# A change to a kernel

A Trainium2 kernel in Tile. Each change is traced through the code before it is run; then its result is given, and at the end why.

## The inputs

From the reference program:

~~~python
D_MODEL = 2048
BATCH = 1
SEQ = 256
DEPTH = 1
GRID_W = 64
CTX_LEN = 256
EPS = 1e-6
MLA_HEADS = 8
MLA_Q_RANK = 512
MLA_KV_RANK = 512
MLA_NOPE = 128
MLA_ROPE = 64
MLA_V = 128
MLA_QK = MLA_NOPE + MLA_ROPE
MLA_SCALE = MLA_QK ** -0.5
ROPE_THETA = 10000.0
ATTN_BLOCK = 128
SGU_WIDTH = 512
SGU_GROUPS = 4
SGU_GROUP_DIM = SGU_WIDTH // SGU_GROUPS
SGU_CHUNK = 128
GLA_HEADS = 4
GLA_DK = 64
GLA_DV = 128
GLA_GATE_RANK = 16
GLA_GATE_NORM = 16.0
GLA_CHUNK = 64
MIX_WIDTH = MLA_HEADS * MLA_V + SGU_WIDTH + GLA_HEADS * GLA_DV
IN_SPLITS = (MLA_Q_RANK, MLA_KV_RANK, MLA_ROPE,
             SGU_WIDTH, SGU_WIDTH,
             GLA_HEADS * GLA_DK, GLA_HEADS * GLA_DK,
             GLA_HEADS * GLA_DV, GLA_HEADS * GLA_DV,
             GLA_GATE_RANK, GLA_GATE_RANK)
D_IN = sum(IN_SPLITS)
MOE_GROUPS = 4
MOE_PER_GROUP = 4
MOE_EXPERTS = MOE_GROUPS * MOE_PER_GROUP
MOE_TOPK = 2
D_EXPERT = 1024
kernel_name = 'hybrid_mla_sgu_gla_hmoe_dit'
~~~

The reference program's inputs, by name, type and shape:

~~~text
x: float32 [1, 256, 2048]
c: float32 [1, 2048]
ctx: float32 [1, 256, 2048]
c_ctx: float32 [2048]
norm1_g: float32 [1, 2048]
norm2_g: float32 [1, 2048]
ada_w: float32 [1, 2048, 12288]
ada_b: float32 [1, 12288]
w_in: float32 [1, 2048, 3680]
mla_q_norm: float32 [1, 512]
mla_w_uq: float32 [1, 512, 1536]
mla_kv_norm: float32 [1, 512]
mla_w_ukv: float32 [1, 512, 2048]
mla_q_gain: float32 [1, 192]
mla_k_gain: float32 [1, 192]
sgu_norm: float32 [1, 4, 128]
sgu_w: float32 [1, 4, 128, 128]
sgu_b: float32 [1, 4, 128]
gla_wg_f: float32 [1, 16, 256]
gla_bg_f: float32 [1, 256]
gla_wg_b: float32 [1, 16, 256]
gla_bg_b: float32 [1, 256]
gla_out_norm: float32 [1, 128]
w_out: float32 [1, 2048, 2048]
moe_w_group: float32 [1, 2048, 4]
moe_b_group: float32 [1, 4]
moe_w_expert: float32 [1, 2048, 16]
moe_b_expert: float32 [1, 16]
moe_w1: float32 [1, 16, 2048, 1024]
moe_w3: float32 [1, 16, 2048, 1024]
moe_w2: float32 [1, 16, 1024, 2048]
~~~

## The kernel

This version passes the check below. Parts that the changes do not touch are left out, as marked.

~~~python
import math
from contextlib import ExitStack, nullcontext
import numpy as np
import concourse.bass as bass
import concourse.tile as tile
from concourse import mybir
from concourse.masks import make_identity
F32 = mybir.dt.float32
F32R = mybir.dt.float32r
I32 = mybir.dt.int32
U8 = mybir.dt.uint8
AF = mybir.ActivationFunctionType
OP = mybir.AluOpType
AX = mybir.AxisListType
PSUM = bass.MemoryType.PSUM
D = 2048
KT = 16
SEQ = 256
EPS = 1e-6
HEADS = 8
NQ = 4
KQ = KT // NQ
# ... lines 23 to 67 left out
def merge(*lists):
    items = []
    for li, l in enumerate(lists):
        for i, f in enumerate(l):
            items.append(((i + 0.5) / len(l), li, i, f))
# ... lines 73 to 77 left out
def pairs(rows):
    return rows.rearrange("p (c q i) -> p c i q", q=128, i=2)
class Kern:
# ... lines 81 to 83 left out
        self.tc, self.nc, self.T, self.out = tc, tc.nc, T, out
        self.tables = None
        self.es = ExitStack()
    def pool(self, **kw):
        if kw.get("space") is None:
            kw["reuse_waits"] = "tile"
        return self.tc.tile_pool(**kw)
    def bank(self, tag, bufs, parts=128, cols=512):
        t = self.ps.tile([128, 512], F32, name="ps" + tag, tag="ps" + tag, bufs=bufs)
# ... lines 93 to 97 left out
    def C(self):
        return self.bank("C", 2)
    def split(self, hi, lo, src):
        self.nc.scalar.activation(hi, src, AF.Copy)
        self.nc.vector.tensor_tensor(lo, src, hi, op=OP.subtract)
    def split_scaled(self, hi, lo, src, col):
        c = self.col[:, col:col + 1]
        self.nc.scalar.activation(hi, src, AF.Copy, scale=c)
        self.nc.vector.scalar_tensor_tensor(lo, src, c, hi, op0=OP.mult, op1=OP.subtract)
    def exp(self, *a, **kw):
        with self.tc.issue_after(self.tables.ins) if self.tables else nullcontext():
            self.last_exp = self.nc.scalar.activation(*a, **kw)
    def rstd(self, pool, ssq, n, w, name):
# ... lines 111 to 116 left out
        self.exp(y, t, AF.Exp, scale=-0.5)
# ... lines 118 to 122 left out
    def part(self, src, cols, k0, nk, pools=None):
        nc = self.nc
        n = nk * sum(c[1] - c[0] for c in cols)
        raw = self.rawp.tile([128, 1024], F32, name="raw", tag="raw")
        hip, lop = pools or (self.hip, self.lop)
        hi = hip.tile([128, 1024], F32R, name="hi", tag="hi")
        lo = lop.tile([128, 1024], F32R, name="lo", tag="lo")
        v = lambda a: a[:, :n].rearrange("p (k c) -> p k c", k=nk)
        o = 0
        for c0, c1 in cols:
            self.last_load = nc.sync.dma_start(v(raw)[:, :, o:o + c1 - c0],
                              src[k0 * 128:(k0 + nk) * 128, c0:c1].rearrange("(k p) c -> p k c", p=128))
            o += c1 - c0
        self.split(hi[:, :n], lo[:, :n], raw[:, :n])
        return v(hi), v(lo)
    def stream(self, src, c0, c1, k0, nk, pools=None):
        per = max(1, 1024 // (c1 - c0))
        hs, ls = [], []
        for k in range(0, nk, per):
            n = min(per, nk - k)
            h, l = self.part(src, [(c0, c1)], k0 + k, n, pools)
            hs += [h[:, i] for i in range(n)]
            ls += [l[:, i] for i in range(n)]
        return hs, ls
    def setup(self):
        nc, tc, T = self.nc, self.tc, self.T
        P = self.es.enter_context
        self.cp = P(self.pool(name="const", bufs=1))
        self.ps = P(self.pool(name="ps", bufs=1, space=PSUM))
        self.cw_dram = P(self.pool(name="dram", bufs=1, space=bass.MemoryType.DRAM)).tile([128, 2, 16], F32, name="cw_dram")
        cp = self.cp
        self.ident = cp.tile([128, 128], F32, name="ident")
        make_identity(nc, self.ident)
        self.ones = cp.tile([128, 128], F32, name="ones")
        nc.gpsimd.memset(self.ones, 1.0)
        self.sc = cp.tile([128, 32], F32, name="sc")
        self.cw = cp.tile([128, 2, 16], F32, name="cw")
        self.mod2 = cp.tile([128, 2, KT], F32, name="mod2")
        nc.scalar.preload_act_table_set(LN_EXP_SET)
    def front_pools(self, es):
        P = es.enter_context
        tc = self.tc
        self.rawp = P(self.pool(name="raw", bufs=6))
        self.hip = P(self.pool(name="hi", bufs=3))
        self.lop = P(self.pool(name="lo", bufs=3))
        self.maccp = P(self.pool(name="macc", bufs=1))
        self.zB = P(self.pool(name="zB", bufs=1))
    def phase1(self):
        nc, tc, T = self.nc, self.tc, self.T
        zA = self.xz.tile([128, 2, D], F32, name="zA", tag="z").rearrange("p a c -> p (a c)")
        self.zxA = zA[:, :2 * X_A].rearrange("p (t c) -> p t c", t=2)
        self.swT = zA[:, 2 * X_A + 1152:2 * X_A + 1664].rearrange("p (g c) -> p g c", g=4)
        self.zcA = zA[:, 2 * X_A:2 * X_A + 1152].rearrange("p (t c) -> p t c", t=2)
        self.zxB = self.zB.tile([128, 2, ZB], F32, name="zxB", tag="zb")
        self.zR_guard = self.pool(name="zR", bufs=1, side="right")
        self.zR = self.zR_guard.__enter__()
        self.zxR = self.zR.tile([128, 2, ZO], F32, name="zxR")
        with ExitStack() as ph, ExitStack() as p1:
            zC = ph.enter_context(self.pool(name="zC", bufs=1, side="right"))
# ... lines 182 to 188 stand in the diff
            wrow = self.zxB[0:24, 0, 1024:1280]
            r256 = lambda a: a.rearrange("(k p) -> k p", p=256)
            r128 = lambda a: a.rearrange("(k p) -> k p", p=128)
            nc.sync.dma_start(crow[0:16], r128(T["c"][0]))
            nc.scalar.dma_start(crow[16:32], r128(T["c_ctx"]))
            self.xs = [self.hp.tile([128, 4, 1024], F32, name="xs0", tag="h3"), ip.tile([128, 4, 1024], F32, name="xs1")]
            self.h_new = lambda q: (ip if q == 0 else self.hp).tile([128, 2, KQ, 512], F32R, name=f"hT{q}", tag=f"h{q}")
            nc.scalar.dma_start(vrow[0:16], r128(T["norm1_g"][0]))
            nc.scalar.dma_start(vrow[16:48], r128(T["ada_b"][0, 0:4096]))
            nc.scalar.dma_start(vrow[48:52], r128(T["mla_q_norm"][0]))
            nc.scalar.dma_start(vrow[52:56], r128(T["mla_kv_norm"][0]))
            nc.scalar.dma_start(vrow[56:57], T["mla_q_gain"][0:1, 0:128])
# ... lines 201 to 203 left out
            nc.scalar.dma_start(wrow[8:24], r256(T["ada_b"][0, 3 * D:5 * D]))
            col = self.col = self.cp.tile([128, 139], F32, name="col")
            for row, n, parts in ((crow, 32, ((0, 0, 32),)), (vrow, 59, ((0, 32, 56), (56, 104, 2), (58, 138, 1)))):
                vps = self.B()
                nc.tensor.transpose(vps[:, :n], row, self.ident[:n, :n])
                for a, c0, m in parts:
                    nc.vector.tensor_copy(col[:, c0:c0 + m], vps[:, a:a + m])
            vps = self.B()
            for i in range(2):
                nc.tensor.transpose(vps[:, i * 24:(i + 1) * 24], wrow.rearrange("r (q i) -> r i q", i=2)[:, i], self.ident[:24, :24])
            for i in range(2):
                nc.vector.tensor_copy(col[:, 88:104].rearrange("p (c i) -> p i c", i=2)[:, i], vps[:, i * 24:i * 24 + 8])
                nc.vector.tensor_copy(col[:, 106:138].rearrange("p (c i) -> p i c", i=2)[:, i], vps[:, i * 24 + 8:i * 24 + 24])
            e = sp.tile([128, 32], F32, name="sil_e")
            nc.scalar.activation(e, self.col[:, 0:32], AF.Exp, scale=-1.0)
# ... lines 219 to 228 stand in the diff
                def f():
                    src = (T["x"] if i < 2 else T["ctx"])[0, (i % 2) * 128:(i % 2 + 1) * 128, :]
                    for u in range(2):
                        nc.sync.dma_start(self.xs[u][:, i], src[:, u * 1024:(u + 1) * 1024])
                    for u in range(2):
                        nc.scalar.activation(self.zxB[:, u, :1024], self.xs[u][:, i], AF.Square, accum_out=ssq[:, u, i:i + 1])
                return f
            def scale(u):
                def f():
                    if u == 0:
                        nc.vector.tensor_tensor(ssq[:, 0], ssq[:, 0], ssq[:, 1], op=OP.add)
                        self.r1 = self.rstd(sp, ssq[:, 0], D, 4, "rs1")
# ... lines 241 to 252 stand in the diff
                rest += merge(l, late) + p
                late = h
            weave(win[1:], rest + late)
            p1.close()
            with ExitStack() as pg:
                kp = pg.enter_context(self.pool(name="gk", bufs=1, side="right"))
                wp = pg.enter_context(self.pool(name="gw", bufs=1, side="right"))
                gla = self.gla_steps(kp, wp)
                w1, w2, w3 = ([f for c in self.CH[i] for f in self.w_in_steps(4, KT, c)] for i in range(3))
                for f in w1[:4]:
                    f()
                nq = len(self.w_in_steps(4, KT, self.CH[0][2]))
                gla[0]()
                consts = self.mixer_consts(wp)
                weave(w1[4:-nq], self.fills())
                consts()
                weave(w1[-nq:] + w2, gla[1:self.NG], self.fills())
                weave(w3, gla[self.NG:], self.fills(), [lambda: self.latents(wp)])
    def ada1(self, f0, nf):
# ... lines 272 to 328 stand in the diff
                full = self.sp.tile([128, 512], F32, name="hfull", bufs=2)
                md = st["md"]
                for v in range(2):
# ... lines 332 to 343 stand in the diff
          [([(1088, 1600)], ("zxB", ZU), None), ([(1600, 2112)], ("zxB", ZV), None), ([(3136, 3648)], ("zxB", ZR), None)]]
    def w_in_steps(self, k0, k1, chunk):
        nc = self.nc
        cols, xd, cd = chunk
        w = sum(c[1] - c[0] for c in cols)
        nt = 4 if cd else 2
        per = 4 if w <= 256 else (3 if w <= 341 else 2)
        acc = []
        def part(kk):
            def f():
                if kk == k0:
                    acc.extend(self.A() for _ in range(nt))
                n = min(per, k1 - kk)
                wh, wl = self.part(self.T["w_in"][0], cols, kk, n)
                for t in range(nt):
                    for p in range(3):
                        ww = wl if p == 2 else wh
                        for k in range(n):
                            q, j = divmod(kk + k, KQ)
                            xw = self.hT[q][1 if p == 1 else 0]
                            nc.tensor.matmul(acc[t][:, :w], xw[:, j, t * 128:(t + 1) * 128], ww[:, k],
                                             start=(kk == k0 and p == 0 and k == 0),
                                             stop=(kk + n == k1 and p == 2 and k == n - 1))
                    if kk + n == k1:
                        name, c = xd if t < 2 else cd
                        dst = getattr(self, name)[:, t % 2, c:c + w]
                        if k0 == 0:
                            nc.scalar.activation(dst, acc[t][:, :w], AF.Copy)
# ... lines 372 to 374 left out
        return [part(kk) for kk in range(k0, k1, per)]
    def ada2_steps(self, sec, acc_fn, fin, bias):
        nc = self.nc
        T = self.T
        st = {}
        def step(h, k):
            def f():
                c0 = sec * D + h * 1024
                if k == 0:
                    st["acc"] = acc_fn(h)
                raw = self.rawp.tile([128, 1024], F32, name="raw", tag="raw")
                nc.sync.dma_start(raw, T["ada_w"][0, k * 128:(k + 1) * 128, c0:c0 + 1024])
                a = st["acc"]
                if k == 0 and not bias:
                    i = nc.vector.tensor_scalar(a, raw, self.sc[:, k:k + 1], None, op0=OP.mult)
                else:
                    i = nc.vector.scalar_tensor_tensor(a, raw, self.sc[:, k:k + 1], a, op0=OP.mult, op1=OP.add)
                if k == KT - 1:
                    fin(a, h)
            return f
        return [step(h, k) for h in range(2) for k in range(KT)]
    def row_fin(self, acc, h, bank=None):
        nc = self.nc
        for j in range(2):
# ... lines 399 to 401 left out
            nc.scalar.activation(acc[:, s], a, AF.Copy)
    def col_fin(self, which):
        def f(acc, h):
            nc = self.nc
            a = self.B()
            for k in range(8):
                nc.tensor.matmul(a[:, k:k + 1], pairs(acc)[:, k // 2, k % 2], self.ones[:, 0:1], start=True, stop=True,
                                 skip_group_check=True)
            s = slice(8 * h, 8 * h + 8)
            m = self.mod2[:, which, s]
            c0 = 106 + 16 * which + 8 * h
            nc.vector.tensor_tensor(m, a[:, :8], self.col[:, c0:c0 + 8], op=OP.add)
# ... lines 414 to 416 left out
    def bias_row(self, pool, name, sec):
        r = pool.tile([128, D], F32, name=name)
        self.nc.gpsimd.memset(r, 0.0)
        self.nc.gpsimd.dma_start(r[0:1], self.T["ada_b"][0:1, sec * D:(sec + 1) * D])
        return r
    def make_fills(self):
        def row(name):
            return lambda h: getattr(self, name)[:, h * 1024:(h + 1) * 1024]
        acc = lambda h: self.maccp.tile([128, 1024], F32, name="macc", tag="macc")
# ... lines 426 to 430 left out
        self.fill = [[steps.pop(0) for _ in range(n)] for n in self.PLAN] + [steps]
# ... lines 432 to 435 left out
    def mixer_consts(self, wp):
        nc = self.nc
        T = self.T
# ... lines 439 to 448 left out
        def turn():
            tp = self.B()
            for g in range(4):
                nc.tensor.transpose(tp[:, g * 128:(g + 1) * 128], sw[:, g], self.ident)
            nc.vector.tensor_copy(self.swT.rearrange("p a b -> p (a b)"), tp)
            bt = self.B()
            nc.tensor.transpose(bt[:, :4], sb, self.ident[:4, :4])
# ... lines 456 to 462 left out
    def sgu_steps(self, kp, wp):
# ... lines 464 to 466 left out
        def acts():
            z = [self.zxB[:, t, ZU:ZU + 1024] for t in range(2)], [self.zxB[:, t, ZR:ZR + 512] for t in range(2)]
            last = self.last_exp
            for zs, fn in zip(z, (AF.Gelu_apprx_tanh, AF.Silu)):
                for zz in zs:
                    with self.tc.issue_after(last.ins):
                        last = nc.scalar.activation(zz, zz, fn)
            with self.tc.issue_after(last.ins):
                self.tables = nc.scalar.preload_act_table_set(LN_EXP_SET)
        def norm():
# ... lines 477 to 482 left out
            for i in range(8):
                nc.scalar.activation(z[i], z[i], AF.Copy, scale=r[:, i:i + 1])
# ... lines 485 to 487 left out
        def gate(g):
            def f():
                p = self.C()
# ... lines 491 to 497 left out
    def to_mix(self, kt, z, c0, col=None):
        tp = self.B()
        for t in range(2):
            self.nc.tensor.transpose(tp[:, t * 128:(t + 1) * 128], z[:, t, c0:c0 + 128], self.ident)
        self.mix_put(kt, tp[:, :256], col)
    def mix_put(self, kt, ps, col=None):
        hi, lo = (a[:, kt % 8] for a in self.mix[kt // 8])
        if col is None:
            self.split(hi, lo, ps)
        else:
            self.split_scaled(hi, lo, ps, col)
    def gla_steps(self, kp, wp):
        nc = self.nc
        T = self.T
        st = {}
        Q0, K0, V0, G0 = ZQ, ZK, ZL, ZG
        def prep():
# ... lines 515 to 526 left out
            nc.gpsimd.tensor_copy(sel[:, LV], self.ident)
            wg = kp.tile([33, 4, 2, 64], F32, name="wg")
            nc.gpsimd.memset(wg, 0.0)
            for d, (w, b) in enumerate((("gla_wg_f", "gla_bg_f"), ("gla_wg_b", "gla_bg_b"))):
# ... lines 531 to 533 left out
            st["S"] = [kp.tile([128, 4, 128], F32, name=f"S{i}") for i in range(2)]
        def low_rank():
# ... lines 536 to 539 left out
            for t in range(2):
                nc.tensor.transpose(tp[:32, t * 128:(t + 1) * 128], self.zxR[:, t, G0:G0 + 32], self.ident)
                nc.tensor.transpose(tp[:32, (2 + t) * 128:(3 + t) * 128], self.zcB[:, t, CG:CG + 32], self.ident)
            nc.vector.tensor_copy(zg[:32, 1:], tp[:32])
            st.update(zg=zg)
        def logsig(out, ps, n):
            a = wp.tile([128, 512], F32, name="ls_a", tag="s2", bufs=2)
            nc.scalar.activation(a[:, :n], ps, AF.Abs)
            self.exp(a[:, :n], a[:, :n], AF.Exp, scale=-1.0)
            self.exp(a[:, :n], a[:, :n], AF.Ln, bias=1.0)
            nc.vector.scalar_tensor_tensor(out, ps, 0.0, a[:, :n], op0=OP.min, op1=OP.subtract)
        wgf = lambda: st["wg"].rearrange("p h d e -> p (h d e)")
        def gates(t):
            p = self.C()
# ... lines 554 to 557 left out
        def kstate(t, g, k, extra):
            p = self.C()
            p4 = p.rearrange("p (h d e) -> p h d e", h=4, d=2)
            ke = wp.tile([128, 4, 2, 64], F32, name="ke")
            for d in range(2):
                seq = [(st["tri"][:, 2 + d], g)]
                if extra is not None and extra[0] == d:
                    seq.append((self.ones, extra[1]))
                for i, (m, gg) in enumerate(seq):
                    nc.tensor.matmul(p4[:, :, d], m, gg[:, :, d], start=(i == 0), stop=(i == len(seq) - 1),
                                     skip_group_check=True)
            self.exp(ke.rearrange("p h d e -> p (h d e)"), p, AF.Exp, scale=1.0 / 16)
# ... lines 570 to 573 left out
        def ctx_state():
            g = [gates(2), gates(3)]
            S = [st["S"][i].rearrange("p h e -> p (h e)") for i in range(2)]
            for t in range(2):
                ke = kstate(2 + t, g[t], self.zcB[:, t, CK:CK + 256], (t, g[1 - t]))
                p = self.B()
                for h in range(4):
                    nc.tensor.matmul(p[:, h * 128:(h + 1) * 128], ke[:, h].rearrange("p d e -> p (d e)"),
                                     self.zcB[:, t, CL + h * 128:CL + (h + 1) * 128], start=True, stop=True,
                                     skip_group_check=True)
                if t == 0:
                    nc.scalar.activation(S[0], p, AF.Copy)
                else:
                    nc.vector.tensor_tensor(S[0], S[0], p, op=OP.add)
                    nc.scalar.activation(S[1], S[0], AF.Copy)
        def states():
            for t in range(2):
                g = st["g", t] = gates(t)
                tt = self.B()
                for h in range(4):
                    nc.tensor.matmul(tt[:, h:h + 1], g[:, h].rearrange("p d e -> p (d e)"), self.ones[:, 0:1],
                                     start=True, stop=True, skip_group_check=True)
                tot = wp.tile([128, 4], F32, name="tot", bufs=2)
                self.exp(tot, tt[:, :4], AF.Exp, scale=1.0 / 16)
                ke = kstate(t, g, self.zxR[:, t, K0:K0 + 256], None)
                p = self.B()
                for h in range(4):
                    nc.tensor.matmul(p[:, h * 128:(h + 1) * 128], ke[:, h].rearrange("p d e -> p (d e)"),
                                     self.zxB[:, t, V0 + h * 128:V0 + (h + 1) * 128], start=True, stop=True, skip_group_check=True)
# ... lines 603 to 607 left out
        def tile_in(t):
            def f():
                g = st["g", t]
                p = self.C()
                nc.tensor.matmul(p, st["zg"][:, t * 128:(t + 1) * 128], wgf(), start=True, stop=True)
                gs = wp.tile([128, 4, 2, 64], F32, name="gs", tag="s2", bufs=2)
                logsig(gs.rearrange("p h d e -> p (h d e)"), p, 512)
                nc.scalar.activation(gs[:, :, 0], g[:, :, 0], AF.Copy)
# ... lines 616 to 618 left out
                self.split(fl(gh), fl(gl), gs.rearrange("p h d e -> p (h d e)"))
                st["gs", t] = gh, gl
                pb = self.C()
                p4 = pb.rearrange("p (h d e) -> p h d e", h=4, d=2)
                for d in range(2):
                    nc.tensor.matmul(p4[:, :, d], st["tri"][:, d], g[:, :, d], start=True, stop=True, skip_group_check=True)
                qe = wp.tile([128, 4, 2, 64], F32, name="qe", tag="s2", bufs=2)
                self.exp(qe.rearrange("p h d e -> p (h d e)"), pb, AF.Exp, scale=1.0 / 16)
# ... lines 627 to 631 left out
                for h in range(4):
                    nc.tensor.transpose(tp[:, h * 128:(h + 1) * 128], qe[:, h].rearrange("p d e -> p (d e)"), self.ident)
                qeT = wp.tile([128, 4, 128], F32, name="qeT")
                nc.scalar.activation(fl(qeT), tp, AF.Copy)
                st["qeT", t] = qeT
                for nm, c0 in (("k2", K0), ("q2", Q0)):
                    z = self.zxR[:, t, c0:c0 + 256].rearrange("p (h e) -> p h e", h=4)
                    d2 = wp.tile([128, 4, 2, 64], F32, name="dup", tag="s2", bufs=2)
                    for d in range(2):
                        nc.scalar.activation(d2[:, :, d], z, AF.Copy)
                    tp = self.B()
                    for h in range(4):
                        nc.tensor.transpose(tp[:, h * 128:(h + 1) * 128], d2[:, h].rearrange("p d e -> p (d e)"), self.ident)
                    r = wp.tile([128, 4, 128], F32, name=nm)
                    nc.scalar.activation(fl(r), tp, AF.Copy)
                    st[nm, t] = r
            return f
        def intra(t, h):
            def f():
                gs, k2, q2 = st["gs", t], st["k2", t][:, h], st["q2", t][:, h]
                if h == 0:
                    st["at"] = wp.tile([128, 4, 128], F32, name="at")
# ... lines 654 to 657 left out
                for c0, c1 in ((0, 512), (512, 896)):
                    e = self.C()
                    nc.tensor.matmul(e[:, :c1 - c0], gs[0][:, h], lev[:, c0:c1], start=True, stop=False)
                    nc.tensor.matmul(e[:, :c1 - c0], gs[1][:, h], lev[:, c0:c1], start=False, stop=True)
                    self.exp(Wf[:, c0:c1], e[:, :c1 - c0], AF.Exp, scale=1.0 / 16)
                qw = wp.tile([128, LV, 128], F32, name="qw")
                nc.vector.tensor_tensor(qw, W, st["qm"], op=OP.mult)
                nc.vector.tensor_tensor(qw, qw, q2[:, None, :].to_broadcast([128, LV, 128]), op=OP.mult)
                nc.vector.tensor_tensor(W, W, k2[:, None, :].to_broadcast([128, LV, 128]), op=OP.mult)
                for half in range(2):
                    a = self.C()
                    for i in range(4):
                        l = half * 4 + i
                        kk, qq = (W[:, l], qw[:, l]) if l < LV else (k2, q2)
                        nc.tensor.matmul(a[:, i * 128:(i + 1) * 128], kk, qq, start=True, stop=True, skip_group_check=True)
                    for i in range(4):
                        l = half * 4 + i
                        if l == 0:
                            nc.scalar.activation(at[:, h], a[:, 0:128], AF.Copy)
                        else:
                            nc.vector.copy_predicated(at[:, h], st["sel"][:, l], a[:, i * 128:(i + 1) * 128])
                if h == 3:
                    o = self.B()
                    S = st["S"][t]
                    for hh in range(4):
                        oo = o[:, hh * 128:(hh + 1) * 128]
                        nc.tensor.matmul(oo, at[:, hh], self.zxB[:, t, V0 + hh * 128:V0 + (hh + 1) * 128],
                                         start=True, stop=False, skip_group_check=True)
                        nc.tensor.matmul(oo, st["qeT", t][:, hh], S[:, hh], start=False, stop=True, skip_group_check=True)
                    nc.scalar.activation(self.zxR[:, t, Q0:Q0 + 512], o, AF.Copy)
            return f
        return [prep, low_rank, ctx_state, states] + [f for t in range(2) for f in [tile_in(t)] + [intra(t, h) for h in range(4)]]
    def gla_fin(self, wp):
        nc = self.nc
        def fin(t):
            def f():
# ... lines 694 to 699 left out
                for h in range(4):
                    oh = o[:, h * 128:(h + 1) * 128]
                    nc.scalar.activation(oh, oh, AF.Copy, scale=r[:, h:h + 1])
# ... lines 703 to 705 left out
    def latents(self, wp):
# ... lines 707 to 711 left out
        for i, z in enumerate(src):
            scr = wp.tile([128, 512], F32, name="l_scr", tag="s2", bufs=2)
            nc.scalar.activation(scr, z, AF.Square, accum_out=ssq[:, i:i + 1])
        r = self.rstd(wp, ssq, 512, 6, "l_r")
        for i, z in enumerate(src):
            nc.vector.tensor_scalar(z, z, r[:, i:i + 1], None, op0=OP.mult)
    def mla_steps(self, lp, wp):
        nc = self.nc
        T = self.T
        st = {}
        def prep():
# ... lines 723 to 734 left out
            nc.vector.tensor_tensor(kr, kr, gk[:, None, :].to_broadcast([128, 4, 64]), op=OP.mult)
# ... lines 736 to 738 left out
        def turn(nm, k):
            zs, c0, n = {"cq": (self.lat[:2], 80, 256), "ckv": (self.lat[2:], 84, 512)}[nm]
            def f():
# ... lines 742 to 744 left out
                for i, z in enumerate(zs):
                    nc.tensor.transpose(tp[:, i * 128:(i + 1) * 128], z[:, k * 128:(k + 1) * 128], self.ident)
                hi, lo = st[nm]
                self.split_scaled(hi[:, k], lo[:, k], tp[:, :n], c0 + k)
            return f
        def rot(pe, cs, n):
# ... lines 751 to 754 left out
            for u in range(2):
                nc.vector.tensor_tensor(bv[:, :, :, u], pv[:, :, :, 1 - u], sv[:, :, :, u].to_broadcast([128, n, 2, 16]), op=OP.mult)
            nc.vector.tensor_tensor(pe, pe, cs[:, 0:1].to_broadcast([128, n, 64]), op=OP.mult)
            nc.vector.tensor_tensor(pe, pe, b, op=OP.add)
        def queries(j):
            def mm():
                wh, wl = self.stream(T["mla_w_uq"][0], j * 384, (j + 1) * 384, 0, 4)
                hi, lo = st["cq"]
                ssq = wp.tile([128, 2, 2], F32, name="q_ssq", bufs=2)
                qg = wp.tile([128, 2, 2, 192], F32, name="qg")
                for t in range(2):
                    a = self.A()
                    i = 0
                    for xw, ww in ((hi, wh), (lo, wh), (hi, wl)):
# ... lines 769 to 772 left out
                    nc.scalar.activation(qg[:, t], av, AF.Copy)
# ... lines 774 to 777 left out
            def post():
# ... lines 779 to 786 left out
                for h in range(2):
                    for t in range(2):
                        o = h * 256 + t * 128
                        nc.tensor.transpose(tp[:, o:o + 128], qg[:, t, h, 0:128], self.ident)
                nc.scalar.activation(qT.rearrange("p h t -> p (h t)"), tp, AF.Copy, scale=self.col[:, 104:105])
# ... lines 792 to 795 left out
                for t in range(2):
                    nc.tensor.transpose(tp[:, t * 128:(t + 1) * 128], pe[:, t].rearrange("p h e -> p (h e)"), self.ident)
                nc.scalar.activation(qp, tp[:, :256], AF.Copy)
                st["qT", j], st["qp", j] = qT, qp
            return mm, post
        def keys(j):
            def mm():
                wh, wl = self.stream(T["mla_w_ukv"][0], j * 512, (j + 1) * 512, 0, 4)
                hi, lo = st["ckv"]
# ... lines 805 to 807 left out
                for t in range(4):
                    a = self.A()
                    i = 0
                    for xw, ww in ((hi, wh), (lo, wh), (hi, wl)):
# ... lines 812 to 815 left out
                    nc.scalar.activation(kn[:, t], av[:, :, 0], AF.Copy)
                    nc.scalar.activation(vv[:, t], av[:, :, 1], AF.Copy)
# ... lines 818 to 821 left out
            def post():
                kn, vv, ssq = st.pop(("k", j))
                nc.vector.tensor_tensor(ssq, ssq, st["pe_ssq"][:, :, None].to_broadcast([128, 4, 2]), op=OP.add)
                r = self.rstd(wp, ssq.rearrange("p t h -> p (t h)"), 192, 8, "k_r")
                k8 = kn.rearrange("p t h e -> p (t h) e")
                nc.vector.tensor_tensor(k8, k8, r[:, :, None].to_broadcast([128, 8, 128]), op=OP.mult)
                kpe = wp.tile([128, 4, 2, 64], F32, name="kpe")
                nc.vector.tensor_tensor(kpe, st["kr"][:, :, None, :].to_broadcast([128, 4, 2, 64]),
                                        r.rearrange("p (t h) -> p t h", t=4)[:, :, :, None].to_broadcast([128, 4, 2, 64]), op=OP.mult)
                kT = wp.tile([128, 2, 512], F32, name="kT", bufs=2)
                for h in range(2):
                    tp = self.B()
                    for t in range(4):
                        nc.tensor.transpose(tp[:, t * 128:(t + 1) * 128], kn[:, t, h], self.ident)
                    nc.scalar.activation(kT[:, h], tp, AF.Copy, scale=self.col[:, 105:106])
                kp = wp.tile([128, 512], F32, name="kp", bufs=2)
                tp = self.B()
                for t in range(4):
                    nc.tensor.transpose(tp[:, t * 128:(t + 1) * 128], kpe[:, t].rearrange("p h e -> p (h e)"), self.ident)
                nc.scalar.activation(kp, tp, AF.Copy)
                st["kT", j], st["kp", j], st["v", j] = kT, kp, vv
            return mm, post
        def attend(j, h):
            def f():
# ... lines 846 to 848 left out
                for t in range(2):
                    ts = slice(t * 128, (t + 1) * 128)
                    s = self.C()
# ... lines 852 to 858 left out
                    self.exp(p, s, AF.Exp, scale=r, bias=mx[:, 1:2], accum_out=mx[:, 2:3])
                    nc.vector.reciprocal(mx[:, 0:1], mx[:, 2:3])
                    nc.scalar.activation(p, p, AF.Copy, scale=mx[:, 0:1])
                    tp = self.B()
                    for k in range(4):
                        nc.tensor.transpose(tp[:, k * 128:(k + 1) * 128], p[:, k * 128:(k + 1) * 128], self.ident)
                    nc.scalar.activation(PT[:, :, ts], tp.rearrange("p (k q) -> p k q", k=4), AF.Copy)
# ... lines 866 to 872 left out
    def phase3(self):
        with ExitStack() as p3:
            lp = p3.enter_context(self.pool(name="lp", bufs=1, side="right"))
            wp = p3.enter_context(self.pool(name="lw", bufs=1, side="right"))
# ... lines 877 to 880 left out
            side = sgu[1:] + self.gla_fin(wp) + mx + my
# ... lines 882 to 884 left out
            weave([qs[0][0]] + tk + [qs[0][1], prep, ks[0][0], ks[0][1]], side, self.fills())
            self.x1 = self.xz.tile([128, 2, D], F32, name="x1", tag="z")
# ... lines 887 to 892 left out
    def out_part(self, j, half, c):
        nc = self.nc
        def f():
# ... lines 896 to 898 left out
            wh, wl = self.part(self.T["w_out"][0], [(j * 512, (j + 1) * 512)], half * 8 + c * 2, 2)
            hi, lo = self.mix[half]
            for t in range(2):
                for p, (xw, ww) in enumerate(((hi, wh), (lo, wh), (hi, wl))):
# ... lines 903 to 906 left out
    def out_first(self, j):
        return lambda: [self.nc.scalar.activation(self.x1[:, t, j * 512:(j + 1) * 512], self.oacc[j, 1][t], AF.Copy) for t in range(2)]
    def phase4(self, wp, kp, keep):
        nc = self.nc
        T = self.T
# ... lines 912 to 930 left out
        def load(j):
            def f():
                old[j] = self.rawp.tile([128, 1024], F32, name="raw", tag="raw").rearrange("p (t c) -> p t c", t=2)
                nc.sync.dma_start(old[j], T["x"][0, :, j * 512:(j + 1) * 512].rearrange("(t p) c -> p t c", p=128))
            return f
# ... lines 936 to 940 left out
        def rows(j):
            cs = slice(j * 512, (j + 1) * 512)
            for t in range(2):
                z, a = x1[:, t, cs], self.oacc[j, 0][t]
                if j < 3:
                    TT(z, a, z, op=OP.add)
                    TT(z, z, self.gate1[:, cs], op=OP.mult)
                    TT(z, z, old[j][:, t], op=OP.add)
                else:
                    g = wp.tile([128, 512], F32, name="wo_t", tag="t2", bufs=3)
                    TT(g, a, self.gate1[:, cs], op=OP.mult)
                    TT(z, z, g, op=OP.add)
            xT = []
            for t in range(2):
                scr = wp.tile([128, 512], F32, name="wo_s", tag="t2", bufs=3)
                nc.scalar.activation(scr, x1[:, t, cs], AF.Square, accum_out=ssq[:, t, j:j + 1])
                tp = self.C()
                for k in range(4):
                    nc.tensor.transpose(tp[:, k * 128:(k + 1) * 128], pairs(x1[:, t, cs])[:, k // 2, k % 2], self.ident)
                xT.append(wp.tile([128, 4, 128], F32, name="x1T", bufs=2))
                nc.scalar.activation(xT[t].rearrange("p a b -> p (a b)"), tp, AF.Copy)
            return xT
# ... lines 963 to 989 left out
        last = [self.out_part(3, 0, c) for c in range(4)]
# ... lines 991 to 995 left out
        s2 = kp.tile([128, 2], F32, name="x1_s2")
        nc.vector.tensor_reduce(s2, ssq, axis=AX.X, op=OP.add)
# ... lines 998 to 1015 left out
        self.earlier = keep.tile([128, 4, 4], F32, name="earlier")
        nc.gpsimd.iota(self.earlier, pattern=[[1, 4], [-1, 4]], base=0, channel_multiplier=0, allow_small_or_imprecise_dtypes=True)
        nc.vector.tensor_scalar(self.earlier, self.earlier, 0.0, None, op0=OP.is_gt)
        self.onesr = keep.tile([128, 128], F32R, name="onesr")
        nc.gpsimd.tensor_copy(self.onesr, self.ones)
        self.before = keep.tile([128, 128], F32R, name="before")
    def route(self, lg, kp, keep):
# ... lines 1023 to 1034 left out
        one = new([2, 5, 4], "one")
        nc.vector.tensor_scalar(one, rank, 0.0, None, op0=OP.is_equal)
# ... lines 1037 to 1052 left out
        two = new([2, 5, 4], "two")
        nc.vector.tensor_scalar(two, rank, 1.0, None, op0=OP.is_equal)
        TT(d, two, one, op=OP.subtract)
# ... lines 1056 to 1072 left out
        for t in range(2):
            cw = self.cw[:, t].rearrange("p (g e) -> p g e", g=4)
# ... lines 1075 to 1094 left out
    def up_rows(self, w, ex, c):
        raw = self.chunk().rearrange("p (i f) -> p i f", i=2)
        self.fetch(raw, self.T[w][0, ex, c * 256:(c + 1) * 256, :].rearrange("(p i) f -> p i f", i=2))
        return raw
    def down_rows(self, ex, f):
        raw = self.chunk()
        self.fetch(raw, self.T["moe_w2"][0, ex, f * 128:(f + 1) * 128, :])
        return raw
    def down_cols(self, ex, f, c0, n):
        raw = self.chunk().rearrange("p (a c) -> p a c", a=2)
# ... lines 1105 to 1108 left out
    def moe(self, keep, es):
        nc, tc, T = self.nc, self.tc, self.T
# ... lines 1111 to 1114 left out
        self.mraw.append((4, P(self.pool(name="mraw2", bufs=4))))
        slots, tid, none = self.slots, self.tid, self.none
        TT = nc.vector.tensor_tensor
        st, scat = {}, []
# ... lines 1119 to 1126 left out
        def gather(g, k4):
# ... lines 1128 to 1130 left out
            for k2 in range(2):
                p = self.B()
                for i in range(2):
# ... lines 1134 to 1138 left out
                    act_op(st["xT", g][:, k].rearrange("p e s -> p (e s)"), pi, AF.Identity,
                           scale=self.mod2[:, 1, k:k + 1], bias=self.mod2[:, 0, k:k + 1])
        def marks(g):
            S = st["S"] = wp.tile([128, 2, 4, 2, CAP], F32, name="S")
# ... lines 1143 to 1148 left out
        def places(g):
# ... lines 1150 to 1167 left out
            for j in range(4):
                st["idx"].append(wp.tile([128, 1], I32, name=f"idx{j}"))
# ... lines 1170 to 1177 left out
        def up(x, cs):
# ... lines 1179 to 1181 left out
            for c in cs:
                raws = [self.ahead.pop(0) if self.ahead else self.up_rows(w, x, c) for w in ("moe_w1", "moe_w3")]
# ... lines 1184 to 1206 left out
        def down(x):
            Z = st["Z"] = [self.A() for _ in range(4)]
            st["zs"] = wp.tile([128, D], F32, name="zs")
            for f in range(0, 8, 2):
                raws = [self.down_rows(x, f + a) for a in range(2)]
# ... lines 1212 to 1216 left out
        def down_last(x):
            Z = st["Z"] = [self.A() for _ in range(4)]
            st["zs"] = wp.tile([128, D], F32, name="zs")
            for half in range(2):
                for f in range(0, 8, 2):
                    raw = self.down_cols(x, f, half * 1024, 512 if half and f == 6 else 1024)
# ... lines 1223 to 1272 left out
    def dense(self):
        nc, tc, T = self.nc, self.tc, self.T
        x1 = self.x1
        fl = nc.values_load(self.flag[0:1, 0:1], min_val=0, max_val=1)
        with tc.If(fl > 0), ExitStack() as es:
# ... lines 1278 to 1280 left out
            hT = kp.tile([128, KT, SEQ], F32, name="d_hT")
            Y = kp.tile([128, 2, D], F32, name="d_Y")
            for t in range(2):
# ... lines 1284 to 1286 left out
                for k in range(KT):
                    tp = self.B()
                    nc.tensor.transpose(tp[:, :128], pairs(xr)[:, k // 2, k % 2], self.ident)
                    nc.scalar.activation(hT[:, k, t * 128:(t + 1) * 128], tp[:, :128], AF.Identity,
                                         scale=self.mod2[:, 1, k:k + 1], bias=self.mod2[:, 0, k:k + 1])
            with tc.For_i(0, 16, 1) as e:
                cw = wp.tile([128, 2, 1], F32, name="d_cw")
# ... lines 1294 to 1362 left out
    arrays, T = {}, {}
    for n, a in feed.items():
        arrays[f"in_{n}_dram"] = a
        T[n] = nc.dram_tensor(f"in_{n}_dram", a.shape, mybir.dt.from_np(a.dtype), kind="ExternalInput").ap()
# ... lines 1367 to 1371 left out
~~~

## The check

Each version is built for the chip and then run in the instruction-level simulator with its race detector on. The run must end, and the outputs must be finite and agree with the reference within bounds. A version can fail by a data race, a semaphore race, a deadlock, NaN or inf, wrong values, a read of memory that it has not written, or a refusal by the build. The simulator fills memory that was never written with NaN and refuses most reads of bytes that still belong to an earlier tile. Tile gives a tile its slot at its first write; tiles of one tag take their slots in the order in which the code first writes them, while other ready work may be reordered; a deadlock over slots is found when the kernel is built. The race detector takes semaphore waits and drains, with what follows from them, as order. Queue order serves between TensorE's matmuls and transposes, except in the row-tile case below; on another engine it does not order a compute instruction's write after an earlier compute instruction's read, whatever the distance. It also counts as data races, when nothing orders them, two engines on one PSUM bank and 32-partition quadrant, reads included; two matmuls from different row tiles of one tiling mode into one bank and quadrant; and two Pool instructions in which different Q7 cores both read or both write the same 16 partitions, the cores being counted from each operand's start partition. A wait on an engine's compute instruction covers its earlier compute instructions. Most reads of SBUF or PSUM bytes last written under another tensor's name are refused, padding included.

## Change 1, to the kernel above

~~~diff
--- before.py
+++ after.py
@@ -182,7 +182,7 @@
             self.zcB = zC.tile([128, 2, CB], F32, name="zcB")
             self.hp = ph.enter_context(self.pool(name="hT", bufs=1, side="right"))
             ip = p1.enter_context(self.pool(name="in", bufs=1, side="right"))
-            self.adap = [p1.enter_context(self.pool(name=n, bufs=2, side="right")) for n in ("ahi", "alo")]
+            self.adap = p1.enter_context(self.pool(name="araw", bufs=4, side="right"))
             sp = self.sp = p1.enter_context(self.pool(name="st", bufs=1, side="right"))
             crow = ip.tile([32, 128], F32, name="crow")
             vrow = ip.tile([59, 128], F32, name="vrow")
@@ -219,10 +219,6 @@
             nc.vector.tensor_scalar(e, e, 1.0, None, op0=OP.add)
             nc.vector.reciprocal(e, e)
             nc.vector.tensor_tensor(self.sc, e, self.col[:, 0:32], op=OP.mult)
-            self.c4 = self.cp.tile([128, KT, 2, 2], F32R, name="c4")
-            scv = self.sc.rearrange("p (v k) -> p k v", v=2)
-            nc.scalar.activation(self.c4[:, :, :, 0], scv, AF.Copy)
-            nc.vector.tensor_tensor(self.c4[:, :, :, 1], scv, self.c4[:, :, :, 0], op=OP.subtract)
             self.hT = {}
             ssq = sp.tile([128, 2, 4], F32, name="ssq")
             def rows(i):
@@ -241,12 +237,12 @@
                     for i in range(4):
                         nc.vector.tensor_scalar(self.xs[u][:, i], self.xs[u][:, i], self.r1[:, i:i + 1], None, op0=OP.mult)
                 return f
-            units = [self.ada1(*u) for u in ((0, 2), (2, 2), (4, 4), (8, 4), (12, 4))]
+            units = [self.ada1(*u) for u in ((0, 2), (2, 2), (4, 4), (8, 8))]
             (l0, p0, h0), (l1, p1_, h1) = units[:2]
             chunks = [c for l in self.CH for c in l]
             chunks = [chunks[1], chunks[0]] + chunks[2:]
             win = [f for c in chunks for f in self.w_in_steps(0, 4, c)]
-            for f in [rows(i) for i in range(4)] + l0[:2] + [scale(0)] + l0[2:] + p0 + h0 + win[:1] + l1 + p1_ + h1 + [scale(1)]:
+            for f in [rows(i) for i in range(4)] + l0[:1] + [scale(0)] + l0[1:] + p0 + h0 + win[:1] + l1 + p1_ + h1 + [scale(1)]:
                 f()
             rest, late = [], []
             for l, p, h in units[2:]:
@@ -272,57 +268,60 @@
         nc = self.nc
         T = self.T
         st = {}
-        cw = nf * 128
-        q, j0 = divmod(f0, KQ)
-        whole = (f0 == 0, False)
-        rows = [2 if w else 4 for w in whole]
+        cw = min(nf * 128, 512)
+        nb = nf * 128 // cw
+        per = 1024 // (cw * nb)
         scv = self.sc.rearrange("p (v k) -> p k v", v=2)
-        def load(sec, k0):
+        place = lambda sec, b: (sec, 64 * b) if nb == 2 else (0, 64 * sec)
+        def load(k0):
             def f():
                 if k0 == 0:
-                    st[sec] = self.C()
-                c0 = sec * D + f0 * 128
-                if whole[sec]:
-                    raw = self.rawp.tile([128, 4, cw], F32, name="raw", tag="raw")
-                    nc.sync.dma_start(raw, T["ada_w"][0, k0 * 128:(k0 + 4) * 128, c0:c0 + cw].rearrange("(k p) c -> p k c", p=128))
-                    for k in range(4):
-                        nc.tensor.matmul(st[sec][:2, :cw], scv[:, k0 + k], raw[:, k], start=(k0 + k == 0), stop=(k0 + k == KT - 1))
-                    return
-                h, l = self.stream(T["ada_w"][0], c0, c0 + cw, k0, 4, self.adap)
-                for part, w in enumerate((h, l)):
-                    for k in range(4):
-                        nc.tensor.matmul(st[sec][:4, :cw], self.c4[:, k0 + k].rearrange("p a b -> p (a b)"),
-                                         w[k], start=(k0 + k == 0 and part == 0),
-                                         stop=(k0 + k == KT - 1 and part == 1))
+                    st["ps"] = [self.C() for _ in range(nb)]
+                raws = []
+                for sec in (1, 0):
+                    raw = self.adap.tile([128, per, nb * cw], F32, name="araw", tag="araw")
+                    c0 = sec * D + f0 * 128
+                    self.last_load = nc.sync.dma_start(raw, T["ada_w"][0, k0 * 128:(k0 + per) * 128, c0:c0 + nb * cw].rearrange("(k p) c -> p k c", p=128))
+                    raws.append((sec, raw))
+                todo = [(k, sec, b, raw) for k in range(per) for sec, raw in raws for b in range(nb)]
+                last = None
+                for k, sec, b, raw in todo:
+                    i, o = place(sec, b)
+                    with self.tc.issue_after(last.ins) if last else nullcontext():
+                        last = nc.tensor.matmul(st["ps"][i][o:o + 2, :cw], scv[:, k0 + k], raw[:, k, b * cw:(b + 1) * cw],
+                                                start=(k0 + k == 0), stop=(k0 + k == KT - 1), skip_group_check=True)
             return f
         def copies():
-            s4 = self.maccp.tile([128, 1024], F32, name="macc", tag="macc")
-            st["s4"] = [s4[:rows[i], i * cw:(i + 1) * cw] for i in range(2)]
+            st["s2"] = {}
+            s2 = self.maccp.tile([128, 1024], F32, name="macc", tag="macc")[:66].rearrange("p (i c) -> p i c", i=2)
             for sec in range(2):
-                nc.scalar.activation(st["s4"][sec], st[sec][:rows[sec], :cw], AF.Copy)
+                for b in range(nb):
+                    i, o = place(sec, b)
+                    st["s2"][sec, b] = s2[o:o + 2, i, :cw]
+                    nc.scalar.activation(st["s2"][sec, b], st["ps"][i][o:o + 2, :cw], AF.Copy)
         def cols():
             cps = self.B()
-            md = self.sp.tile([128, 2, KQ, 2], F32, name="md", bufs=2)[:, :, :nf]
+            md = self.sp.tile([128, 2, 8, 2], F32, name="md", bufs=2)[:, :, :nf]
             for sec in range(2):
-                n = rows[sec]
                 for j in range(nf):
-                    o = sec * 16 + j * n
-                    nc.tensor.transpose(cps[:, o:o + n], st["s4"][sec][:, j * 128:(j + 1) * 128], self.ident[:n, :n])
-                cv = cps[:, sec * 16:sec * 16 + nf * n].rearrange("p (k v a) -> p k v a", k=nf, v=2)
+                    c = sec * 16 + j * 2
+                    b, jj = divmod(j * 128, cw)
+                    o = place(sec, b)[1]
+                    nc.tensor.transpose(cps[:, c:c + 2], st["s2"][sec, b][:, jj:jj + 128], self.ident[o:o + 2, o:o + 2])
+                cv = cps[:, sec * 16:sec * 16 + nf * 2].rearrange("p (k v) -> p k v", v=2)
                 b = self.col[:, 48 + 16 * sec + f0:48 + 16 * sec + f0 + nf]
-                nc.vector.tensor_tensor(md[:, sec], cv[:, :, :, 0], b[:, :, None].to_broadcast([128, nf, 2]), op=OP.add)
-                if not whole[sec]:
-                    nc.vector.tensor_tensor(md[:, sec], md[:, sec], cv[:, :, :, 1], op=OP.add)
+                nc.vector.tensor_tensor(md[:, sec], cv, b[:, :, None].to_broadcast([128, nf, 2]), op=OP.add)
             g = self.col[:, 32 + f0:32 + f0 + nf]
             nc.vector.scalar_tensor_tensor(md[:, 1], md[:, 1], 1.0, g[:, :, None].to_broadcast([128, nf, 2]),
                                            op0=OP.add, op1=OP.mult)
             st["md"] = md
-            if j0 == 0:
-                h = self.h_new(q)
-                self.hT[q] = (h[:, 0], h[:, 1])
         def hcol(j):
             def f():
                 k = f0 + j
+                q, kq = divmod(k, KQ)
+                if kq == 0:
+                    h = self.h_new(q)
+                    self.hT[q] = (h[:, 0], h[:, 1])
                 tp = self.B()
                 for i in range(4):
                     nc.tensor.transpose(tp[:, i * 128:(i + 1) * 128], self.xs[k // 8][:, i, k % 8 * 128:(k % 8 + 1) * 128], self.ident)
@@ -332,12 +331,9 @@
                     nc.scalar.activation(full[:, v * 256:(v + 1) * 256], tp[:, v * 256:(v + 1) * 256], AF.Identity,
                                          scale=md[:, 1, j, v:v + 1], bias=md[:, 0, j, v:v + 1])
                 hi, lo = self.hT[q]
-                self.split(hi[:, j0 + j], lo[:, j0 + j], full)
+                self.split(hi[:, kq], lo[:, kq], full)
             return f
-        out = []
-        for k0 in range(0, KT, 4):
-            out += [load(1, k0), load(0, k0)]
-        return out, [copies, cols], [hcol(j) for j in range(nf)]
+        return [load(k0) for k0 in range(0, KT, per)], [copies, cols], [hcol(j) for j in range(nf)]
     CH = [[([(2368, 2624), (3648, 3680)], ("zxR", ZK), ("zcB", CK)), ([(2624, 3136)], ("zxB", ZL), ("zcB", CL)),
            ([(2112, 2368)], ("zxR", ZQ), None)],
           [([(0, 512)], ("zxA", 0), None), ([(512, 800)], ("zxA", 512), ("zcA", 0)), ([(800, 1088)], ("zxA", 800), ("zcA", 288))],
~~~

### Trace

1. The hunks, in order.
- a. `adap` becomes one pool `araw` of 4 slots, in place of `ahi` and `alo` of 2 each.
- b. `c4` (F32R) and its two writers are removed.
- c. The units become (0,2), (2,2), (4,4), (8,8); `scale(0)` moves after `l0[:1]`.
- d. `load`: new `cw`, `nb`, `per`, `place`; both sections in one step; fp32 matmuls into tag `psC` at partitions 0 and 64, chained by `issue_after`.
- e. `copies`: `macc` is viewed as `[:66]` by 2 by 512.
- f. `cols`: `md` grows to [128,2,8,2]; transposes read `s2` at partition `o` with `ident[o:o + 2, o:o + 2]` into one `psB` bank.
- g. `h_new` moves into `hcol`, indexed by `divmod(k, KQ)`.

2. Shapes. nf=2 gives cw=256, nb=1, per=4, four loads. nf=4 gives cw=512, nb=1, per=2, eight loads. nf=8 gives cw=512, nb=2, per=1, sixteen loads. Each `araw` tile holds 1024 fp32, 4 KiB per partition. Four slots make 16 KiB, as 2+2 slots of 4 KiB did before. `md` grows from 64 to 128 bytes per slot. The last unit reads columns `sec * D + 1024` to `sec * D + 2048`, the rest of each section. The last load has k0=15 and rows 1920 to 2048. All of it is in range.

3. `araw` slots. Each load writes two tiles. Load 0 takes two slots and load 1 the other two. Load 2 waits for the matmuls of load 0, which need only `sc`, their DMAs and a C bank. No cycle arises here.

4. Do two groups in one bank clear each other's written-bits? With nb=1, `place` gives (0,0) for sec 0 and (0,64) for sec 1. With nb=2, bank `sec` holds b=0 at partition 0 and b=1 at partition 64. The Trainium skill, "PSUM — Partial Sum Buffer", states that a starting matmul clears the bits of its bank only on the quadrants it writes, and that groups in different quadrants are independent. Outputs at 0:2 and 64:66 lie in quadrants 0 and 2. Each group has `start` at k0+k=0 and `stop` at 15, so each sum is whole. All these matmuls contract over partitions 0 to 127, so they belong to one row tile and differ only in column position.

5. Operands of the matmuls. `scv[:, k0 + k]` is [128,2] fp32 and the `raw` slice is [128,cw] fp32, with cw at most 512, one bank. No F32R operand is mixed in. `sc` is written in full by the `tensor_tensor` that stays. `c4` was read only in removed lines among the printed lines.

6. C slots (`bufs` 2). Units with nb=1 take one bank; (8,8) takes both at k0=0. The previous bank is released by that unit's `copies`, and `rest += merge(l, late) + p` places these ahead of the next unit's loads. `hcol` uses B and the `win` steps use A. The two banks of (8,8) are therefore obtainable.

7. `copies`. With nb=1, sec 0 writes `s2[0:2, 0, :cw]` and sec 1 writes `s2[64:66, 0, :cw]`. With nb=2, sec i writes `s2[0:2, i]` and `s2[64:66, i]`. Input and output start on the same partition. ScalarE and TensorE in different quadrants of a C bank do not collide. The reads in `cols`, `[:, jj:jj + 128]` with jj below cw, stay inside written bytes.

8. `cols`, indices. The first write, sec 0 and j=0, goes to columns 0:2. For nf=8 and j=4, `divmod(512, 512)` gives b=1, jj=0, o=64, c=8. The last write, sec 1 and j=7, goes to columns 30:32. `cv` reads `nf * 2` columns from `sec * 16`, all written. Column v matches `md[..., v]`, and the bias columns end at 48+16+16=80. `b` is reassigned to the bias after the inner loop, which recomputes it on each trip. `ident[64:66, 64:66]` is a 2 by 2 identity. The values are right.

9. `cols`, tile positions. The Trainium skill, "TensorE: Matmul & The Clock Gate", states that a transpose is a matmul and that the row of its tile is the start partition of its SBUF operands. With o=0 both operands are on partitions 0:2, row tile 0. With o=64 both are on 64:66, row tile 64. All have two contraction partitions and 128 output partitions, so the tiling mode is the same. All write the single tile `cps = self.B()`, partitions 0 to 127, which is one bank and all four quadrants. Before the change every transpose read `s4[:rows[i]]` and `ident[:n, :n]` from partition 0, so the second row tile is new.

10. Does a wait separate the row tiles? Queue order does not serve across row tiles. The PSUM page gives the same rule: two row tiles cannot use one bank together, and software has to synchronise them. For nb=1 the switch is at the section boundary. The order is the sec 0 transposes, then `tensor_tensor(md[:, 0], cv, ...)` on VectorE reading `cps`, then the sec 1 transposes. Tile serialises accesses of two engines to the same bank within a tile. VectorE thus waits for the row 0 transposes, and the row 64 transposes wait for VectorE. That chain of waits closes the suspicion for units (0,2), (2,2) and (4,4).

11. Unit (8,8). For sec 0, j=0 to 3 have o=0 and j=4 to 7 have o=64, all inside the inner loop, before the VectorE read. Between j=3 (columns 6:8) and j=4 (columns 8:10) no other engine touches `cps`. j=4 waits on the ScalarE copy of `s2[0, 1]`, which itself waited on the matmuls into C. Those come earlier than j=0 to 3, so that wait does not cover them. No `issue_after` stands here, and it would give queue order only. Sec 1 repeats the pattern at columns 22:24 and 24:26. This is a pair of TensorE writes from different row tiles into one bank and quadrant, with no wait between them on any schedule.

12. `hcol`. `h_new(q)` is called at k=0, 4, 8 and 12, each before the `split` into `hi[:, kq]`. `win[:1]` runs after `h0` and reads k=0,1 when its width exceeds 341 (chunk 1, w=512, per=2). Tag `h3` shares one slot with `xs0`. `xs0` is read for k below 8, and those `hcol` steps are `late` of unit (4,4), merged before k=12 first writes `hT3`. The slot is free by then.

13. `scale(0)`. It follows all four `rows` and precedes `h0`, so `r1` and `xs[0]` are ready. `scale(1)` precedes k=8.

14. Weighing. Shapes, slots, written-bits and values close in steps 2 to 8, 12 and 13. Every operand starts at partition 0 or 64, so a refusal by the build is not expected. The row-tile pair of step 11 is unordered on every schedule, and the check counts it as a data race. The forecast is a PSUM bank race in `cols` of unit (8,8), between the transposes j=3 and j=4.

Verdict before the run: it fails with a data race (chance of passing: 17 in 100).

### Result

The version failed with a data race.

~~~text
PsumBankConflict: PSUM bank conflict (core 0): PE WRITE(psB_1018) and the earlier PE WRITE(psB_1018) both use PSUM bank 0, partitions 0-31, and nothing orders them: the earlier instruction is PE instruction #480 and engine PE is only synchronized with PE instructions through #476. PSUM collision: two Tensor Engine matmuls from different row tiles (stationary operands at SBUF partitions 0 and 64, tiling mode 32x128) write the same PSUM bank quadrant (partitions 0-127 and 0-127) without ordering. The PE array runs different row tiles of one tiling mode concurrently; on trn2 this is NRT error 1004 (PSUM_COLLISION) at 4 or more fp32 columns per matmul and silently wrong sums at 1-2 columns.
Prior Instruction I-1023 :  PE Matmult out=[dt.float32@psB_1018_set+6:[[512, 128], [1, 2]]] in=[dt.float32@ident_64_set:[[128, 2], [1, 2]], dt.float32@macc_993_set+384:[[1024, 2], [1, 128]]] start_tensor_calc=True stop_tensor_calc=True is_transpose=True tile_size=(32, 128) tile_position=(0, 0) 
Current Instruction I-1024 :  PE Matmult wait:S[Activation_49]>=80 out=[dt.float32@psB_1018_set+8:[[512, 128], [1, 2]]] in=[dt.float32@ident_64_set+8256:[[128, 2], [1, 2]], dt.float32@macc_993_set+65536:[[1024, 2], [1, 128]]] start_tensor_calc=True stop_tensor_calc=True is_transpose=True tile_size=(32, 128) tile_position=(64, 0) 
~~~

## Trying a fix

Step 11 found it: I-1023 (columns +6, tile_position (0, 0)) and I-1024 (columns +8, tile_position (64, 0)) share psB_1018, ordered only through PE #476. Every bank in `cols` has to hold one row tile, so each `(sec, b)` gets its own tile.

~~~diff
--- before.py
+++ after.py
@@ -301,15 +301,16 @@
                     nc.scalar.activation(st["s2"][sec, b], st["ps"][i][o:o + 2, :cw], AF.Copy)
         def cols():
-            cps = self.B()
             md = self.sp.tile([128, 2, 8, 2], F32, name="md", bufs=2)[:, :, :nf]
+            n = cw // 128
             for sec in range(2):
-                for j in range(nf):
-                    c = sec * 16 + j * 2
-                    b, jj = divmod(j * 128, cw)
+                for b in range(nb):
+                    cps = self.B()
                     o = place(sec, b)[1]
-                    nc.tensor.transpose(cps[:, c:c + 2], st["s2"][sec, b][:, jj:jj + 128], self.ident[o:o + 2, o:o + 2])
-                cv = cps[:, sec * 16:sec * 16 + nf * 2].rearrange("p (k v) -> p k v", v=2)
-                b = self.col[:, 48 + 16 * sec + f0:48 + 16 * sec + f0 + nf]
-                nc.vector.tensor_tensor(md[:, sec], cv, b[:, :, None].to_broadcast([128, nf, 2]), op=OP.add)
+                    for j in range(n):
+                        nc.tensor.transpose(cps[:, j * 2:j * 2 + 2], st["s2"][sec, b][:, j * 128:(j + 1) * 128], self.ident[o:o + 2, o:o + 2])
+                    cv = cps[:, :n * 2].rearrange("p (k v) -> p k v", v=2)
+                    c0 = 48 + 16 * sec + f0 + b * n
+                    bias = self.col[:, c0:c0 + n]
+                    nc.vector.tensor_tensor(md[:, sec, b * n:(b + 1) * n], cv, bias[:, :, None].to_broadcast([128, n, 2]), op=OP.add)
             g = self.col[:, 32 + f0:32 + f0 + nf]
             nc.vector.scalar_tensor_tensor(md[:, 1], md[:, 1], 1.0, g[:, :, None].to_broadcast([128, nf, 2]),
~~~

Each `psB` tile now receives transposes from one row tile only. When its slot is reused, the next first write waits for the VectorE read, which waited for the earlier transposes. Only one such tile has to be live at a time, so no slot cycle arises. Unit (8,8) takes four tiles in turn, and its bias slices still end at column 80. The remaining risk is a second fault that the first one hid. Chance of passing: 84 in 100.

The patched version passed the check.

The run confirms that the patched version passes; it was not run on a chip. The patch cures the fault. "Every bank in `cols` has to hold one row tile" is too strong: a wait at the switch also serves, as in step 10. The split was therefore not needed for the units with `nb` of 1, which now use two tiles. Given up are the shared bank and, in unit (8,8), one add per section, now two.

## Why change 1 failed

The deciding rule comes from the message and from the Trainium skill, "PSUM — Partial Sum Buffer", which agree: different row tiles of one tiling mode must not write one bank and quadrant without synchronisation. The original kernel also packed these transposes into one `cps`, but all operands started at partition 0, so queue order sufficed.

A chip would likely be harmed: the page reports silently wrong sums for such writes at 1 to 2 columns, and these are 2 wide; neither version was run on a chip.

The trace in hindsight. The forecast was right. Step 11 decided it.

Step 12 says "those `hcol` steps are `late` of unit (4,4)"; only k=4 to 7 are, and k=0 to 3 run in `h0` and `h1`. Its conclusion stands.

Steps 6 and 9 rested on the left-out `A` and `B`; the message shows `psB_1018` in bank 0. Step 5 rested on no left-out reader of `c4`, which the patched version settles. Step 10 rested on Tile's same-bank serialisation; the first report falls in unit (8,8), so the earlier units likely passed the detector. The build did not refuse, as step 14 expected.

To carry over. When a change moves the SBUF operands of a transpose or matmul to another start partition, list the row tile of each TensorE write into a shared PSUM tile. Check that a semaphore wait or a drain, direct or through another engine, and not queue order alone, stands at every switch between row tiles of one tiling mode within one bank and quadrant, including switches inside an inner loop.
